# A change to a kernel

A Trainium2 kernel in raw Bass. Each change is traced through the code before it is run; then its result is given, and at the end why.

## The inputs

From the reference program:

~~~python
D_MODEL = 1024
BATCH = 1
SEQ = 512
DEPTH = 2
HEAD_DIM = 64
D_FF = 4 * D_MODEL
RMS_EPS = 1e-6
RWKV_HEADS = 8
RWKV_WIDTH = RWKV_HEADS * HEAD_DIM
RWKV_DECAY_LORA = 64
RWKV_A_LORA = 64
RWKV_GATE_LORA = 128
RWKV_GN_EPS = 6.4e-4
RWKV_SIZES = (RWKV_WIDTH, RWKV_WIDTH, RWKV_WIDTH, RWKV_DECAY_LORA, RWKV_A_LORA, RWKV_GATE_LORA)
RWKV_COLS = sum(RWKV_SIZES)
GDN_HEADS = 8
GDN_WIDTH = GDN_HEADS * HEAD_DIM
GDN_CONV = 4
GDN_CHUNK = 64
GDN_SIZES = (3 * GDN_WIDTH, GDN_HEADS, GDN_HEADS, GDN_WIDTH)
GDN_COLS = sum(GDN_SIZES)
EVEN_COLS = RWKV_COLS + GDN_COLS
EVEN_MIX_WIDTH = RWKV_WIDTH + GDN_WIDTH
DSA_HEADS = 8
DSA_KV_HEADS = 2
DSA_GROUP = DSA_HEADS // DSA_KV_HEADS
DSA_WIDTH = DSA_HEADS * HEAD_DIM
IDX_HEADS = 8
IDX_DIM = 64
DSA_TOPK_MAX = 256
DSA_Q_BLOCK = 128
MOBA_HEADS = 8
MOBA_WIDTH = MOBA_HEADS * HEAD_DIM
MOBA_BLOCK = 256
MOBA_TOPK = 3
MOBA_Q_BLOCK = 32
ODD_COLS = sum(ODD_SIZES)
ODD_MIX_WIDTH = DSA_WIDTH + MOBA_WIDTH
~~~

The reference program's inputs, by name, type and shape:

~~~text
x: float32 [1, 512, 1024]
norm1_g: float32 [2, 1024]
norm2_g: float32 [2, 1024]
mlp_w1: float32 [2, 1024, 4096]
mlp_w2: float32 [2, 4096, 1024]
ev_w_in: float32 [1, 1024, 3856]
ev_w_out: float32 [1, 1024, 1024]
rwkv_mu: float32 [1, 1792]
rwkv_w0: float32 [1, 512]
rwkv_w2: float32 [1, 64, 512]
rwkv_a0: float32 [1, 512]
rwkv_a2: float32 [1, 64, 512]
rwkv_g2: float32 [1, 128, 512]
rwkv_k_k: float32 [1, 512]
rwkv_k_a: float32 [1, 512]
rwkv_r_k: float32 [1, 8, 64]
rwkv_lnx_w: float32 [1, 512]
rwkv_lnx_b: float32 [1, 512]
gdn_conv_w: float32 [1, 4, 1536]
gdn_a_log: float32 [1, 8]
gdn_dt_bias: float32 [1, 8]
gdn_norm_w: float32 [1, 64]
od_w_in: float32 [1, 1024, 2888]
od_w_out: float32 [1, 1024, 1024]
dsa_q_norm: float32 [1, 64]
dsa_k_norm: float32 [1, 64]
idx_k_ln_w: float32 [1, 64]
idx_k_ln_b: float32 [1, 64]
moba_q_norm: float32 [1, 64]
moba_k_norm: float32 [1, 64]
~~~

## The kernel

This version passes the check below. Parts that the changes do not touch are left out, as marked.

~~~python
from contextlib import ExitStack, contextmanager
import numpy as np
import concourse.bass as bass
from concourse import mybir
F32 = mybir.dt.float32
F32R = mybir.dt.float32r
I32 = mybir.dt.int32
ALU = mybir.AluOpType
ACT = mybir.ActivationFunctionType
AX = mybir.AxisListType
P = 128
SEQ = 512
D = 1024
DFF = 4096
HD = 64
KT = D // P
TT = SEQ // P
W = SEQ
NH = 8
PAIRS = NH // 2
# ... lines 21 to 25 left out
USLOT = UW + NH
# ... lines 27 to 42 left out
        self.eng, self.sem, self.n, self.loops = eng, sem, 0, []
# ... lines 44 to 64 left out
def trunk_kernel(nc, a, out):
    ctx = ExitStack()
    with ctx:
        def sem(name):
            return ctx.enter_context(nc.semaphore(name))
        ARENA, PARTS = 53000, 28224
        X_HI, PW_HI, X_LO = 6696, 12968, 46704
        with nc.sbuf_tensor("below_x_hi", [P, X_HI], F32), nc.sbuf_tensor("x_hi", [P, KT, W], F32R) as PH, \
                nc.sbuf_tensor("below_pw", [P, PW_HI - X_HI - KT * W], F32), \
                nc.sbuf_tensor("pw_hi", [P, 3, KT, P], F32R) as PWH, nc.sbuf_tensor("pw_lo", [P, 3, KT, P], F32R) as PWL:
            pass
        lower = ctx.enter_context(nc.sbuf_tensor("lower", [P, PARTS], F32))
        with nc.sbuf_tensor("below_x_lo", [P, X_LO - PARTS], F32), nc.sbuf_tensor("x_lo", [P, KT, W], F32R) as PL:
# ... lines 78 to 82 left out
        AH, AL, HL, HH = (parts(n_, 1, KT, W)[:, 0] for n_ in ("a_hi", "a_lo", "h_lo", "h_hi"))
        WH, WL = parts("w_hi", 2, KT, USLOT), parts("w_lo", 2, KT, USLOT)
        ps = ctx.enter_context(nc.psum_tensor("ps", [P, 8, 512], F32))
        bank = [ps[:, i, :] for i in range(8)]
# ... lines 87 to 101 left out
        XT = grid(carve(KT * W), KT, W)
        o_const = carve(4 * P)
        CONST = flat(o_const, 4 * P)
        IDENT, ONES, HEADS2, INCL = (flat(o_const + i * P, P) for i in range(4))
# ... lines 106 to 123 left out
        BETA, GLOG, GTMP, GCUM = by_chunk(NH), by_chunk(NH), by_chunk(NH), by_chunk(NH)
# ... lines 125 to 149 left out
        XIN = grid(o_gqkv, TT, D)
        PR, PR2 = flat(o_z, P), flat(o_z + P, P)
        SQ = [None] + [grid(o_ring + 4 * W, KT, W)] * 3
# ... lines 153 to 158 left out
        JUNK, DIAG, ABF = flat(o_g, D), flat(o_bon, W), flat(o_gqkv + 8 * W, W)
        SQ_KK, SQ_GQ = [SQ_KKS[:, c * W:(c + 1) * W] for c in range(4)], [Z[:, c, :] for c in range(4)]
        SQ_GK = [WA, GD, G2, LW2]
        HALVES = (slice(0, HD), slice(HD, P))
# ... lines 163 to 214 left out
        RSW = [flat(o_score + 4 * W + i * P, P) for i in range(3)]
        assert o_score + 4 * W + 3 * P <= PARTS
        OUTT = grid(work, TT, D)
# ... lines 218 to 227 left out
        bank_filled, bank_read = sem("bank_filled"), sem("bank_read")
# ... lines 229 to 247 left out
        q_out, q_m1, q_m2 = [71, 214], [80, 223], [88, 231]
# ... lines 249 to 253 left out
        q_fin = 287
        VIW = P + NH
        u_out, u_mlp = [0, 48], [4, 52]
        u_ikv, u_iq, u_kv, u_dq, u_mq, u_mk, u_mv = 36, 37, 39, 40, 42, 44, [46, 47]
        (dma_gain, dma_par, dma_late, dma_out, ident, consts, squares, rms, h_ready, topk_rounds,
         pads_zero, lora_shifted, lora_act, conv_out, conv_used, kk_ready, sq_grp, rs_grp, bonus_in, gate_in, gate_ln,
         glog_ready, gcum_ready, l0_dve, l0_act, mix_ready, h1_ready, h_hi, h_lo, mix_hi, mix_lo, hi_ready,
         lo_ready, h1_sq, h1_hi, sq_sum, p_filled, pw_hi, pw_lo, p_hi, p_lo, token_sq, diag_ready) = (sem(n) for n in (
             "dma_gain dma_par dma_late dma_out ident consts squares rms h_ready topk_rounds "
# ... lines 263 to 269 stand in the diff
        (f_grow, f_kt, f_vr, f_vg, f_btok, f_ktok, f_kk, f_bd, f_kd, f_mkv, f_ks, f_u, f_y,
         f_qs, f_sr, f_sg, f_or, f_og, f_tr, f_tg) = (sem(n) for n in (
             "f_grow f_kt f_vr f_vg f_btok f_ktok f_kk f_bd f_kd f_mkv f_ks f_u f_y "
             "f_qs f_sr f_sg f_or f_og f_tr f_tg").split())
        (e_diff, e_dn, e_up, e_ra, e_kb, e_gtri, e_dsub, e_dt, r_kt, r_vr, r_vg, r_btok, r_ktok,
         r_kk, r_lt, r_rbm, r_kd, r_mkv, r_x1, r_ks, r_u, r_y, r_rs, e_state, e_og, e_oc,
         e_sqg, e_sqr, e_var, e_ln, e_rstd, e_on, r_tr, r_tg) = (sem(n) for n in (
             "e_diff e_dn e_up e_ra e_kb e_gtri e_dsub e_dt r_kt r_vr r_vg r_btok r_ktok "
             "r_kk r_lt r_rbm r_kd r_mkv r_x1 r_ks r_u r_y r_rs e_state e_og e_oc "
             "e_sqg e_sqr e_var e_ln e_rstd e_on r_tr r_tg").split())
        (inv_m, inv_q0, inv_x, inv_xm, inv_y, inv_t, inv_q, inv_done) = (sem(n) for n in (
# ... lines 281 to 290 stand in the diff
        VALUES, SUMS = 7, 6
        def slope(b, p):
            return float(np.float32(2.0) ** np.float32(-0.5 * (2 * (b % PAIRS * 2 + p) + b // PAIRS + 1)))
        MIXED = (4, 5, 6, 7, 0, 1, 2, 3)
        LAST_OR, SPARE = 2, (2, 0)
        def sums_to(n):
            return (0, 0, KT - 1, 2 * KT - 4, 3 * KT - 5)[n]
        def rows_of(n):
            return n % TT, slice((n % TT) * P, (n % TT + 1) * P), P * (n % TT + 1)
# ... lines 300 to 307 left out
        x_rows = a["x"][0].rearrange("(t p) d -> p t d", p=P)
# ... lines 309 to 311 left out
        def _(sp):
            def rows(dst, vec):
                sp.dma_start(dst, vec).then_inc(dma_par, 16)
            def parameters():
# ... lines 316 to 327 left out
                for dst, vec in ((ALOG, a["gdn_a_log"].broadcast_to([P, NH])),
                                 (DTB, a["gdn_dt_bias"].broadcast_to([P, NH])),
                                 (LW2[0:HD, :], a["rwkv_w2"][0]), (LW2[HD:P, :], a["rwkv_a2"][0]),
                                 (G2, a["rwkv_g2"][0])):
                    sp.dma_start(dst, vec).then_inc(dma_late, 16)
            for u, (_, _, col, w) in enumerate(tiles):
                if u >= 2:
# ... lines 335 to 341 stand in the diff
                if u >= 2:
                    sp.wait_ge(lo_ready, dyn + (u - 1))
            def load_raw(u, cols, at=0):
                sp.dma_start(RAW[:, u % 2, :, at:at + cols.shape[-1]], kmaj(cols))\
                  .then_inc(raw_full[u % 2], 16)
            def w_out(l):
# ... lines 348 to 351 left out
            def mlp(l):
                w1, w2 = a["mlp_w1"][l], a["mlp_w2"][l].rearrange("(r p) n -> p r n", p=P)
                with sp.Fori(0, 4) as i:
                    for v in range(8):
                        u = u_mlp[l] + v
# ... lines 357 to 359 left out
                        else:
                            sp.dma_start(RAW[:, u % 2, :, 0:UW], w2[:, bass.ds(i * 8, 8), (v - 4) * UW:(v - 3) * UW])\
                              .then_inc(raw_full[u % 2], 16)
            sp.wait_ge(inv_done, 2 * TT)
            sp.wait_ge(f_mkv, TT)
# ... lines 365 to 367 left out
            for half in range(2):
                load_raw(u_ikv, od[:, OD_IK:OD_IK + HD], at=half * HD)
# ... lines 370 to 377 left out
            for g in range(2):
                for half in range(2):
                    load_raw(u_kv, od[:, OD_K + g * HD:OD_K + (g + 1) * HD], at=(2 * g + half) * HD)
            for u0, col in ((u_dq, 0), (u_mq, OD_MQ), (u_mk, OD_MQ + 512)):
                for v in range(2):
                    columns(u0 + v, col + v * UW)
            for v in range(2):
                columns(u_mv[v], OD_MV + v * UW)
# ... lines 386 to 394 stand in the diff
                if q >= 8:
                    pe.wait_ge(bank_read, dyn + (q - 7))
                return bank[q % 8]
            def keep_busy(o, n):
                for _ in range(n):
                    pe.matmul(o, ONES, CONST, start=True, stop=True)
            def norm(n):
                o = take(q_norm[n])
                pe.wait_ge(sq_sum, sums_to(n + 1))
                pe.matmul(o[:, :], ONES, SQ[n][:, 0, :], start=True, stop=False)
                for k in range(KT - 2, KT):
                    pe.wait_ge(squares, KT * (n - 1) + k + 1)
                    mm = pe.matmul(o[:, :], ONES, SQ[n][:, k, :], start=False, stop=(k == KT - 1))
                mm.then_inc(bank_filled, 1)
            def products(o, pairs, waits=None):
                n_ = len(pairs)
                for i_, (k, wh, wl, xh, xl) in enumerate(pairs):
                    if waits is not None:
                        waits[0](k)
                    pe.matmul(o, wh, xh, start=(i_ == 0), stop=False)
                    pe.matmul(o, wl, xh, start=False, stop=False)
                for i_, (k, wh, wl, xh, xl) in enumerate(pairs):
                    if waits is not None:
                        waits[1](k)
                    mm = pe.matmul(o, wh, xl, start=False, stop=(i_ == n_ - 1))
                return mm
            def bank_of(q):
                if q >= 8:
                    pe.wait_ge(p_read[readers[q - 8]], p_reads(q - 8))
                return bank[q % 8]
            def tile(u):
# ... lines 426 to 428 left out
                products(o[0:w, :], [(k, PWH[:, u % 3, k, 0:w], PWL[:, u % 3, k, 0:w], PH[:, k, :], PL[:, k, :])
                                     for k in range(KT)]).then_inc(p_filled, 1)
            def first_tiles():
# ... lines 432 to 438 left out
                for u in range(2):
                    for k in range(KT):
                        pe.wait_ge(p_read[0], p_reads(pq["x"] + k))
                        mm = pe.matmul(o[u], PWH[:, u, k, :], PL[:, k, :], start=False, stop=(k == KT - 1))
                    mm.then_inc(p_filled, 1)
            def head_sums0(name, squared):
                for c in range(4):
                    pe.matmul(bank_of(pq[name] + c), HEADS2, squared[c], start=True, stop=True).then_inc(p_filled, 1)
            pe.wait_ge(ident, 1)
# ... lines 448 to 455 stand in the diff
                mm.then_inc(p_filled, 1)
            first_tiles()
            o = bank_of(pq["norm"])
            pe.wait_ge(diag_ready, 1)
            for i in range(TT):
                mm = pe.matmul(o[:, i * P:(i + 1) * P], ONES, DIAG[:, i * P:(i + 1) * P], start=True, stop=True)
            mm.then_inc(p_filled, 1)
            o = bank_of(pq["par1"])
            pe.wait_ge(dma_par, 16 * (N_PAR - 2))
            pe.transpose(o[:, 0:NPC], PR[0:NPC, :], IDENT[0:NPC, 0:NPC])
            pe.transpose(o[:, P:P + 7], PR2[0:7, :], IDENT[0:7, 0:7]).then_inc(p_filled, 1)
# ... lines 467 to 469 left out
            pe.wait_ge(p_read[0], p_reads(pq["ab"]))
            for i in range(TT):
                mm = pe.transpose(o[:, 16 * i:16 * i + 16], ABF[0:16, i * P:(i + 1) * P], IDENT[0:16, 0:16])
            mm.then_inc(p_filled, 1)
# ... lines 474 to 491 left out
            for part in HALVES:
                for i, rows in enumerate(HALVES):
                    mm = pe.matmul(o[part, 64 + 32 * i:96 + 32 * i], HEADS2[:, rows], wide(GLOG),
                                   start=True, stop=True)
            mm.then_inc(p_filled, 1)
# ... lines 497 to 515 left out
            pe.wait_ge(p_read[0], p_reads(pq["Z"]))
            def turn(b, src, done):
                for j in range(PAIRS):
                    mm = pe.transpose(bank[b][:, j * P:(j + 1) * P], src[:, j, :], IDENT)
                mm.then_inc(done, 1)
            def toks(s, k):
                return slice(s * P + k * HD, s * P + (k + 1) * HD)
            def head_products(s, b, lhs, span, done):
                two = span.rearrange("p (a n) -> p a n", a=2)
                for j in range(PAIRS):
                    for k, first in ((0, 0), (1, 0), (0, 1), (1, 1)):
# ... lines 527 to 529 left out
                        mm = pe.matmul(ps[HALVES[k], b + p, j * P:(j + 1) * P].rearrange("p (a t) -> p a t", a=2),
                                       lhs[part, j, toks(s, k)], two[part, :, at:at + HD], start=True, stop=True)
                mm.then_inc(done, 1)
            def both_halves(b, mats, vals, start):
                for h_ in range(NH):
                    j, q = h_ // 2, h_ % 2
                    for part in HALVES:
                        mm = pe.matmul(ps[part, b, h_ * HD:(h_ + 1) * HD], mats[part, j, q, :], vals[part, j, q, :],
                                       start=(start and h_ == 0), stop=True, skip_group_check=True)
                return mm
            def one_half(k, b, mats, vals):
                part = HALVES[k]
                for h_ in range(NH):
                    j, q = h_ // 2, h_ % 2
                    mm = pe.matmul(ps[part, b, h_ * HD:(h_ + 1) * HD], mats[part, j, q, :], vals[part, j, q, :],
                                   start=True, stop=True)
                return mm
            def by_state(s, k, col, lhs, state, b=4):
                for j in range(PAIRS):
                    for p in range(2):
                        mm = pe.matmul(ps[HALVES[k], b + p, col + j * HD:col + (j + 1) * HD],
                                       lhs[HALVES[p], j, toks(s, k)], state[HALVES[p], j, :], start=True, stop=True)
                return mm
# ... lines 553 to 619 left out
            def state_sums(s, k, reads_above=True):
# ... lines 621 to 623 left out
                def outer(b, lhs, rhs, start):
                    for j in range(PAIRS):
                        for p in range(2):
                            mm = pe.matmul(ps[HALVES[p], b, j * HD:(j + 1) * HD], lhs[part, j, p, :],
                                           rhs[part, j, p, :], start=(start and j == 0), stop=True,
                                           skip_group_check=True)
                    return mm
# ... lines 631 to 635 left out
            def half_added(k, b, mats, vals):
                part = HALVES[k]
                for h_ in range(NH):
                    j, q = h_ // 2, h_ % 2
                    mm = pe.matmul(ps[part, b, h_ * HD:(h_ + 1) * HD], mats[part, j, q, :], vals[part, j, q, :],
                                   start=False, stop=True, skip_group_check=True)
                return mm
# ... lines 643 to 720 left out
            pe.wait_ge(bank_read, Q0)
            pe.sem_inc(bank_filled, Q0)
            def split_unit(u, q, xh, xl, dyn_u=0, dyn_q=0, waits=None, ks=tuple(range(KT))):
                pe.wait_ge(lo_ready, dyn_u + (u + 1))
                for b in range(2):
                    cols = slice(b * P, (b + 1) * P)
                    products(take(q + b, dyn_q)[:, :],
                             [(k, WH[:, u % 2, k, cols], WL[:, u % 2, k, cols], xh[:, k, :], xl[:, k, :])
                              for k in ks], waits if b == 0 else None).then_inc(bank_filled, 1)
# ... lines 730 to 735 stand in the diff
                        split_unit(u_mlp[l] + v, q_m1[l] + 2 * v, AH, AL, i * 8, i * 16)
                    hidden = (lambda k: pe.wait_ge(h1_hi, i * 8 + (32 * l + k + 1)),
                              lambda k: pe.wait_ge(h1_ready, i * 8 + (32 * l + 4 + k + 1)))
                    for v in range(4):
                        split_unit(u_mlp[l] + 4 + v, q_m2[l] + 2 * v, HH, HL, i * 8, i * 16,
                                   hidden if v == 0 else None)
                n, u = 2 * l + 1, u_mlp[l]
                pe.wait_ge(lo_ready, u + 1)
                sums, tile0, tile1 = take(q_norm[n]), take(q_m1[l]), take(q_m1[l] + 1)
                for k in range(KT):
                    pe.wait_ge(h_hi, KT * (n - 1) + k + 1)
                    for b, o in enumerate((tile0, tile1)):
                        cols = slice(b * P, (b + 1) * P)
                        pe.matmul(o[:, :], WH[:, u % 2, k, cols], AH[:, k, :], start=(k == 0), stop=False)
                        pe.matmul(o[:, :], WL[:, u % 2, k, cols], AH[:, k, :], start=False, stop=False)
                pe.wait_ge(sq_sum, sums_to(n + 1))
                pe.matmul(sums[:, :], ONES, SQ[n][:, 0, :], start=True, stop=True).then_inc(bank_filled, 1)
                for b, o in enumerate((tile0, tile1)):
                    cols = slice(b * P, (b + 1) * P)
                    for k in range(KT):
                        pe.wait_ge(h_lo, KT * (n - 1) + k + 1)
                        mm = pe.matmul(o[:, :], WH[:, u % 2, k, cols], AL[:, k, :], start=False,
# ... lines 758 to 765 stand in the diff
                mlp(l)
            projected(0, HH, HL, (lambda k: pe.wait_ge(mix_hi, MIXED.index(k) + 1),
                                  lambda k: pe.wait_ge(mix_lo, MIXED.index(k) + 1)), MIXED)
            norm(2)
            keep_busy(take(q_norm[2] + 1)[:, :], 5)
            u = u_ikv
            pe.wait_ge(lo_ready, u + 1)
            products(take(q_ik)[:, :], [(k, WH[:, u % 2, k, 0:P], WL[:, u % 2, k, 0:P], HH[:, k, :],
                                         HL[:, k, :]) for k in range(KT)], normed_split(2)).then_inc(bank_filled, 1)
            def token_major(o, i, wh, wl):
                rows = slice(i * P, (i + 1) * P)
                return products(o, [(k, HH[:, k, rows], HL[:, k, rows], wh[:, k, :], wl[:, k, :])
                                    for k in range(KT)])
            for v in range(2):
                o = take(q_v + v)
                for i in range(2):
                    mm = token_major(o[:, i * VIW:(i + 1) * VIW], 2 * v + i, WH[:, u % 2, :, P:USLOT],
                                     WL[:, u % 2, :, P:USLOT])
                mm.then_inc(bank_filled, 1)
            def unit_tile(u, b, q):
                cols = slice(b * P, (b + 1) * P)
                pe.wait_ge(lo_ready, u + 1)
                products(take(q)[:, :], [(k, WH[:, u % 2, k, cols], WL[:, u % 2, k, cols], HH[:, k, :], HL[:, k, :])
                                         for k in range(KT)]).then_inc(bank_filled, 1)
            def mv(v):
                u = u_mv[v]
                pe.wait_ge(lo_ready, u + 1)
                for i in range(TT):
                    token_major(take(q_mv[v * TT + i])[:, 0:UW], i, WH[:, u % 2, :, 0:UW],
                                WL[:, u % 2, :, 0:UW])\
                        .then_inc(bank_filled, 1)
            def index_products(i):
                for hh in range(NH):
                    p, j = hh % 2, hh // 2
                    pe.matmul(take(q_idx[(i - 1) * NH + hh])[:, 0:P * (i + 1)],
                              L1[p * HD:(p + 1) * HD, 16 + j, i * P:(i + 1) * P],
                              L1[p * HD:(p + 1) * HD, 20, 0:P * (i + 1)],
                              start=True, stop=True).then_inc(bank_filled, 1)
            pe.wait_ge(bank_read, q_ik + 1)
            pe.matmul(take(q_ikm)[:, :], HEADS2, L1[:, 20, :], start=True, stop=True).then_inc(bank_filled, 1)
            split_unit(u_iq, q_iq[0], HH, HL)
            pe.wait_ge(n_sq, 1)
            pe.matmul(take(q_ikv)[:, :], HEADS2, SQ1[0][:, 0, :], start=True, stop=True).then_inc(bank_filled, 1)
            split_unit(u_iq + 1, q_iq[2], HH, HL)
            pe.wait_ge(n_used, 1)
            pe.wait_ge(bank_read, q_iq[3] + 1)
# ... lines 812 to 815 left out
            def head_sums(n, q, x):
                pe.wait_ge(n_sq, n)
                for t in range(x.shape[1]):
                    pe.matmul(take(q + t)[:, :], HEADS2, x[:, t, :], start=True, stop=True)\
                        .then_inc(bank_filled, 1)
            for v in range(2):
                split_unit(u_dq + v, q_dq[2 * v], HH, HL)
            head_sums(2, q_k2n, SQK)
            split_unit(u_mq, q_mq[0], HH, HL)
            head_sums(3, q_dqn, SQ1[0])
            split_unit(u_mq + 1, q_mq[2], HH, HL)
            split_unit(u_mk, q_mk[0], HH, HL)
            head_sums(4, q_mqn, SQ1[1])
            split_unit(u_mk + 1, q_mk[2], HH, HL)
# ... lines 830 to 833 left out
            pe.wait_ge(bank_read, q_out[1])
            def scores(n):
                i, rows, wdt = rows_of(n)
                b = n // TT
                for p in range(2):
                    if n >= 2:
                        pe.wait_ge(at_z, 2 * (n - 2) + p + 1)
                    part = slice(p * HD, (p + 1) * HD)
                    pe.matmul(bank[n % 2 * 2 + p][:, 0:wdt], L1[part, b, rows], L1[part, 8 + b, 0:wdt],
                              start=True, stop=True).then_inc(at_qk, 1)
            def turned(n):
                i, rows, wdt = rows_of(n)
                for p in range(2):
                    pe.wait_ge(at_p, 2 * n + p + 1)
                    if n >= 1:
                        pe.wait_ge(at_pt[p], n)
                    for s in range(i + 1):
                        mm = pe.transpose(bank[4 + p][:, s * P:(s + 1) * P],
                                          ZB[n % NZ][:, p, s * P:(s + 1) * P], IDENT)
                    mm.then_inc(at_t, 1)
            def values(b):
                if b >= 1:
                    pe.wait_ge(at_pv, b)
                for p in range(2):
                    pe.wait_ge(at_pt[p], TT * (b + 1))
                for s in range(TT):
                    for p in range(2):
                        mm = pe.matmul(bank[VALUES][p * HD:(p + 1) * HD, s * P:W],
# ... lines 862 to 864 left out
                mm.then_inc(at_o, 1)
            def row_sums(n):
                i, rows, _ = rows_of(n)
                pe.wait_ge(at_rw, n + 1)
                if i == 0 and n >= TT:
                    pe.wait_ge(at_rb, n // TT)
                mm = pe.transpose(bank[SUMS][:, rows], RSW[n % 3], IDENT)
                mm.then_inc(at_rs, 1)
# ... lines 873 to 880 left out
                    if n > LAG:
                        row_sums(n - LAG - 1)
                    if n - LAG >= TT and (n - LAG) % TT == 0:
                        values((n - LAG) // TT - 1)
            row_sums(STEPS - 1)
            values(2 * PAIRS - 1)
# ... lines 887 to 900 stand in the diff
            def filled(q, dyn=0):
                act.wait_ge(bank_filled, dyn + (q + 1))
            def src(q):
                return bank[q % 8]
# ... lines 905 to 911 stand in the diff
                    act.activation(SQ[n][:, k, :], XT[:, k, :], ACT.Square).then_inc(squares, 1)
                    if n % 2 == 1:
                        act.activation(AH[:, k, :], XT[:, k, :], ACT.Copy,
                                       scale=pc("norm2", n // 2 * KT + k)).then_inc(h_hi, 1)
                    between(k)
                filled(q_norm[n])
                act.wait_ge(bank_read, q_norm[n])
                act.activation(RS[n], src(q_norm[n])[:, :], ACT.Ln, bias=RMS_EPS, scale=1.0 / D)\
                   .then_inc(bank_read, 1)
                act.wait_ge(bank_read, q_norm[n] + 1)
                act.activation(RS[n], RS[n], ACT.Exp, scale=-0.5).then_inc(rms, 1)
            def weight_hi(u, dyn=0, q_done=None, dyn_q=0):
                act.wait_ge(raw_full[u % 2], dyn + raw_count(u))
                if q_done is not None:
                    filled(q_done, dyn_q)
                w = unit_cols(u)
                act.activation(WH[:, u % 2, :, 0:w], RAW[:, u % 2, :, 0:w], ACT.Copy).then_inc(hi_ready, 1)
            def h_split(n):
                for k in range(KT):
                    act.wait_ge(h_ready, k + 1)
                    act.activation(HH[:, k, :], SQ[n][:, k, :], ACT.Copy).then_inc(h_hi, 1)
            def tile_hi(u):
# ... lines 934 to 937 left out
                act.activation(PWH[:, u % 3, :, 0:w], PRAW[:, u % 2, :, 0:w], ACT.Copy).then_inc(pw_hi, 1)
            def inverse_norm(name, squared):
                q = pq[name]
                for c in range(4):
                    act.wait_ge(p_filled, q + c + 1)
                    act.activation(squared[c], bank[(q + c) % 8], ACT.Ln, bias=1e-6).then_inc(p_read[1], 1)
                act.wait_ge(p_read[1], p_reads(q + 3))
# ... lines 945 to 951 left out
            def silu0(i):
                act.wait_ge(p_read[0], p_reads(tile_q[15 + i]))
                act.activation(GQKV[:, i, :], GQKV[:, i, :], ACT.Silu).then_inc(conv_used, 1)
            tile_hi(0)
            act.wait_ge(p_read[0], p_reads(pq["par0"]))
            for k in range(KT):
                act.wait_ge(p_filled, pq["x"] + k + 1)
                act.activation(PH[:, k, :], bank[(pq["x"] + k) % 8], ACT.Copy, scale=pc("norm1", k)).then_inc(p_hi, 1)
                if k == 3:
                    tile_hi(1)
            for i in range(TT):
                act.activation(JUNK, XIN[:, i, :], ACT.Square, accum_out=SSQ[:, i:i + 1]).then_inc(token_sq, 1)
# ... lines 964 to 967 left out
            act.activation(RS[0], bank[q % 8], ACT.Ln, bias=RMS_EPS, scale=1.0 / D).then_inc(p_read[1], 1)
            act.wait_ge(p_read[1], p_reads(q))
# ... lines 970 to 972 left out
            for x in range(len(tiles)):
                if x + 3 < len(tiles):
                    tile_hi(x + 3)
                if x == 1:
                    act.wait_ge(p_read[0], p_reads(pq["lora0"]))
                    act.activation(WA[0:HD, :], WA[0:HD, :], ACT.Tanh).then_inc(lora_act, 1)
                if x == 2:
                    act.wait_ge(p_read[0], p_reads(pq["lora1"]))
# ... lines 981 to 987 left out
                if x == 6:
                    for c in range(4):
                        for i, (dst, bias) in enumerate(((BON, "w0"), (B, "a0"))):
                            q = pq["wa"] + 2 * c + i
                            act.wait_ge(p_filled, q + 1)
                            act.activation(dst[:, c, :], bank[q % 8], ACT.Sigmoid, bias=pc(bias, c))\
                               .then_inc(p_read[1], 1)
                if x == 7:
                    for c in range(4):
                        q = pq["g"] + c
                        act.wait_ge(p_filled, q + 1)
                        act.activation(G[:, c, :], bank[q % 8], ACT.Copy).then_inc(p_read[1], 1)
# ... lines 1000 to 1002 left out
                if x == 15:
# ... lines 1004 to 1010 left out
                    last.then_inc(p_read[1], 1)
# ... lines 1012 to 1041 left out
            def token_rows(s):
# ... lines 1043 to 1045 left out
                act.activation(flat4(VR[s % 2]), bank[0], ACT.Copy).then_inc(r_vr, 1)
                act.wait_ge(f_vg, s + 1)
                act.activation(flat4(VG[s % 2]), bank[1], ACT.Copy).then_inc(r_vg, 1)
# ... lines 1049 to 1051 left out
                act.activation(flat4(BTOK[s % 2]), bank[2], ACT.Copy).then_inc(r_btok, 1)
                act.wait_ge(f_ktok, s + 1)
                act.activation(flat4(KTOK[s % 2]), bank[3], ACT.Copy).then_inc(r_ktok, 1)
# ... lines 1055 to 1157 left out
            def mlp(l):
                def quarter(i, units):
                    for v in range(8):
                        if v < 4:
                            for b in (2 * v, 2 * v + 1):
                                sq = SQT[:, b % 4, :]
                                act.wait_ge(bank_read, i * 16 + (q_m1[l] + b + 1))
                                act.activation(sq, sq, ACT.Square).then_inc(h1_sq, 1)
                                act.wait_ge(h1_sq, i * 8 + (32 * l + b + 1))
                                act.activation(HH[:, b, :], sq, ACT.Copy).then_inc(h1_hi, 1)
                        if v < units:
                            weight_hi(u_mlp[l] + 2 + v, i * 64, q_m1[l] + 2 * v + 1, i * 16)
                with act.Fori(0, 3) as i:
                    quarter(i, 8)
                quarter(3, 6)
            for k in MIXED:
                act.wait_ge(mix_ready, 2 * TT - 1 if k >= 4 else 2 * TT)
                act.activation(HH[:, k, :], (R if k < 4 else GQ)[:, k % 4, :], ACT.Copy).then_inc(mix_hi, 1)
# ... lines 1176 to 1183 left out
            def evacuate(q, tile):
                filled(q)
                act.activation(L1[:, tile, :], src(q)[:, :], ACT.Copy).then_inc(bank_read, 1)
            evacuate(q_ik, 20)
            for v in range(2):
                filled(q_v + v)
                for i in range(2):
                    vin = src(q_v + v)[:, i * VIW:i * VIW + P].rearrange("p (g d) -> p g d", g=2)
                    act.activation(VALL[:, 2 * v + i, 0:512].rearrange("p (g r d) -> p g r d", g=2, r=4),
                                   vin.unsqueeze(2).broadcast_to([P, 2, 4, HD]), ACT.Copy)
                act.activation(IW[:, 2 * v:2 * v + 2, :],
                               src(q_v + v)[:, 0:2 * VIW].rearrange("p (i c) -> p i c", i=2)[:, :, P:VIW],
                               ACT.Copy, scale=float(NH) ** -0.5).then_inc(bank_read, 1)
# ... lines 1197 to 1199 left out
            act.wait_ge(bank_read, q_ikm + 1)
# ... lines 1201 to 1203 left out
            def mv(v):
                for i in range(TT):
                    q = q_mv[v * TT + i]
                    filled(q)
                    act.activation(VALL[:, i, 512 + v * UW:512 + (v + 1) * UW],
                                   src(q)[:, 0:UW], ACT.Copy).then_inc(bank_read, 1)
            def inverse_rms(q, x):
                for c in range(x.shape[1]):
                    filled(q + c)
                    act.activation(x[:, c, :], src(q + c)[:, :], ACT.Ln, bias=RMS_EPS,
                                   scale=1.0 / HD).then_inc(bank_read, 1)
                act.wait_ge(bank_read, q + x.shape[1])
# ... lines 1216 to 1221 left out
            for i in range(1, TT):
                for hh in range(NH):
                    filled(q_idx[u])
                    if u >= 4:
                        act.wait_ge(idx_acc, u - 3)
                    act.activation(RT[:, u % 4, 0:P * (i + 1)], src(q_idx[u])[:, 0:P * (i + 1)],
                                   ACT.Relu, scale=float(HD) ** -0.5).then_inc(bank_read, 1)
# ... lines 1229 to 1232 left out
            act.wait_ge(bank_read, q_k[1] + 1)
# ... lines 1234 to 1238 left out
            def squares_of(x, q_last, sq):
                act.wait_ge(bank_read, q_last + 1)
# ... lines 1241 to 1259 left out
            def probs(n):
                i, rows, wdt = rows_of(n)
                if n >= 8:
                    act.wait_ge(at_ri, n - 7)
                for p in range(2):
                    col = n % 8 * 2 + p
                    act.wait_ge(at_z, 2 * n + p + 1)
                    z = ZB[n % NZ][:, p, 0:wdt]
                    act.activation(z, z, ACT.Exp, bias=NMX[:, col:col + 1], scale=-1.0,
                                   accum_out=RSUM[:, col:col + 1]).then_inc(at_p, 1)
            def out_turned(n):
                i, rows, wdt = rows_of(n)
                b = n // TT
                act.wait_ge(at_t, 2 * n + 1)
                if i == 0 and b >= 2:
                    act.wait_ge(at_o, b - 1)
                act.activation(PT[b % 2][0][:, 0:i + 1, rows],
                               bank[4][:, 0:wdt].rearrange("p (s t) -> p s t", t=P),
                               ACT.Copy).then_inc(at_pt[0], 1)
            def sums_out(b):
                act.wait_ge(at_rs, TT * (b + 1))
                if b >= 1:
                    act.wait_ge(at_pv, b)
                act.activation(RB, bank[SUMS][:, :], ACT.Copy).then_inc(at_rb, 1)
            def mixed(b):
                act.wait_ge(at_pv, b + 1)
                act.activation(HH[:, b, :], PV[b % 2], ACT.Copy).then_inc(mix_hi, 1)
# ... lines 1287 to 1291 left out
                    if m > TT and m % TT == 1:
                        sums_out(m // TT - 1)
                    if m > TT and m % TT == 3:
                        mixed(m // TT - 1)
                    out_turned(m)
            sums_out(2 * PAIRS - 1)
            mixed(2 * PAIRS - 1)
# ... lines 1299 to 1308 stand in the diff
            mul, add, sub = ALU.mult, ALU.add, ALU.subtract
            def filled(q, dyn=0):
                dve.wait_ge(bank_filled, dyn + (q + 1))
            def src(q):
                return bank[q % 8]
            dve.sem_inc(h1_ready, 4)
# ... lines 1315 to 1317 left out
            def read0(ins, q):
                ins.then_inc(p_read[0], 1)
                dve.wait_ge(p_read[0], p_reads(q))
            read0(dve.tensor_copy(PC[:, 0:32], filled0(pq["par0"])[:, 0:32]), pq["par0"])
            for k in range(KT):
                o = bank[(pq["x"] + k) % 8]
                dve.wait_ge(p_hi, k + 1)
                dve.tensor_copy(XT[:, k, :], o)
                dve.scalar_tensor_tensor(out=PL[:, k, :], in0=o, scalar=pc("norm1", k), in1=as_f32(PH[:, k, :]),
                                         op0=mul, op1=sub).then_inc(p_read[0], 1)
            dve.wait_ge(token_sq, TT)
            for i in range(TT):
                ins = dve.tensor_scalar(DIAG[:, i * P:(i + 1) * P], IDENT, SSQ[:, i:i + 1], None, mul)
# ... lines 1331 to 1345 left out
            def convolved(name, c, i):
# ... lines 1347 to 1355 left out
                ins.then_inc(p_read[0], 1)
# ... lines 1357 to 1362 left out
            for c, dst in enumerate((WA, GD)):
                _, ins = shifted(dst, "lora%d" % c, 0, 12 + c)
                ins.then_inc(p_read[0], 1)
# ... lines 1366 to 1378 left out
            for i, col in enumerate((DQN, MQN)):
                half = slice(i * PAIRS, (i + 1) * PAIRS)
                dve.tensor_scalar(QW[:, half], QSCALE[:, half], pc2(col), None, mul)
# ... lines 1382 to 1389 left out
            for c in range(4):
                cum = CUM[:, c, :, :].rearrange("p k t -> p (k t)")
                dve.wait_ge(p_read[1], p_reads(pq["wa"] + 2 * c))
# ... lines 1393 to 1398 left out
            dve.wait_ge(p_read[1], p_reads(pq["wa"] + 7))
# ... lines 1400 to 1423 left out
            for c in range(4):
                q = pq["bon"] + c
                dve.tensor_tensor(BON[:, c, :], filled0(q), V[:, c, :], mul).then_inc(p_read[0], 1)
# ... lines 1427 to 1442 left out
            def gated_inputs():
# ... lines 1444 to 1446 left out
                dve.wait_ge(p_read[1], sum(readers))
                dve.sem_inc(bank_read, Q0)
# ... lines 1449 to 1676 left out
            def mlp(l):
                dve.wait_ge(rms, 2 * l + 2)
                def relu(i, b):
                    q = q_m1[l] + b
                    filled(q, i * 16)
                    dve.wait_ge(h1_ready, i * 8 + (32 * l + b + 1))
                    dve.scalar_tensor_tensor(out=SQT[:, b % 4, :], in0=src(q)[:, :], scalar=0.0, in1=RS[2 * l + 1],
                                             op0=ALU.max, op1=mul).then_inc(bank_read, 1)
                def hidden_lo(i, b):
                    dve.wait_ge(h1_hi, i * 8 + (32 * l + b + 1))
                    dve.tensor_tensor(HL[:, b, :], SQT[:, b % 4, :], as_f32(HH[:, b, :]), sub).then_inc(h1_ready, 1)
# ... lines 1688 to 1693 left out
                def add_out(i, k):
                    filled(q_m2[l] + k, i * 16)
                    dve.tensor_tensor(XT[:, k, :], XT[:, k, :], src(q_m2[l] + k)[:, :], add)\
                       .then_inc(bank_read, 1)
                with dve.Fori(0, 3) as i:
# ... lines 1699 to 1710 left out
            filled(q_ikm)
            dve.wait_ge(bank_read, q_ikm)
            dve.scalar_tensor_tensor(out=IK, in0=src(q_ikm)[:, :], scalar=-1.0 / HD, in1=IK,
                                     op0=mul, op1=add).then_inc(ik_centred, 1)
            dve.wait_ge(ik_centred, 1)
            dve.sem_inc(bank_read, 1)
# ... lines 1717 to 1721 left out
            for i in range(1, TT):
                for hh in range(NH):
                    wdt = P * (i + 1)
                    dve.wait_ge(bank_read, q_idx[u] + 1)
# ... lines 1726 to 1737 left out
            with dve.Fori(0, rounds) as r:
# ... lines 1739 to 1774 left out
            def score(n, p):
                i, rows, wdt = rows_of(n)
                b, col = n // TT, n % 8 * 2 + p
                dve.wait_ge(at_qk, 2 * n + p + 1)
                if n >= NZ:
                    dve.wait_ge(at_t, 2 * (n - NZ) + p + 1)
                if n >= 8:
                    dve.wait_ge(at_p, 2 * (n - 8) + p + 1)
                dve.tensor_tensor_reduce(out=ZB[n % NZ][:, p, 0:wdt],
                                         in0=BIAS[:, b // PAIRS, bias_off(i):bias_off(i) + wdt],
                                         in1=bank[n % 2 * 2 + p][:, 0:wdt], scale=slope(b, p), scalar=3.0e38,
                                         op0=add, op1=ALU.min, accum_out=NMX[:, col:col + 1]).then_inc(at_z, 1)
            def out_turned(n):
                i, rows, wdt = rows_of(n)
                b = n // TT
                dve.wait_ge(at_t, 2 * n + 2)
                if i == 0 and b >= 2:
                    dve.wait_ge(at_o, b - 1)
                dve.tensor_copy(PT[b % 2][1][:, 0:i + 1, rows],
                                bank[5][:, 0:wdt].rearrange("p (s t) -> p s t", t=P)).then_inc(at_pt[1], 1)
            def inverse(n):
                cols = slice(n % 8 * 2, n % 8 * 2 + 2)
                dve.wait_ge(at_p, 2 * n + 2)
                if n >= 8:
                    dve.wait_ge(at_rw, n - 7)
                dve.reciprocal(RINV[:, cols], RSUM[:, cols]).then_inc(at_ri, 1)
            def scaled_values(b):
                dve.wait_ge(at_rb, b + 1)
                dve.wait_ge(at_o, b + 1)
                if b >= 2:
                    dve.wait_ge(mix_lo, KT + b - 1)
                dve.tensor_tensor(PV[b % 2], bank[VALUES][:, :], RB, mul).then_inc(at_pv, 1)
# ... lines 1807 to 1811 left out
                    inverse(n - 1)
                m = n - LAG
                if m >= 0:
                    if m > TT and m % TT == 2:
                        scaled_values(m // TT - 1)
                    out_turned(m)
# ... lines 1818 to 1823 stand in the diff
            mul = ALU.mult
            FULL = grid(o_kk, LEVELS, P)
            def select(x, base, pattern, cm, fill, op=ALU.is_ge):
                t.link(pool.affine_select(out=x, in_=x, pattern=pattern, compare_op=op, fill=fill,
                                          base=base, channel_multiplier=cm))
            t.step(pool.memset(IDENT, 0.0))
# ... lines 1830 to 1835 left out
            pool.affine_select(out=IDENT, in_=IDENT, pattern=[[-1, P]], compare_op=ALU.not_equal, fill=1.0,
# ... lines 1837 to 1871 left out
            for part in HALVES:
                t.link(pool.tensor_copy(MERGE[part], FULL[part, :, part]))
                t.link(pool.tensor_copy(INCLC[part], INCL[part, part]))
                t.link(pool.tensor_copy(EYEC[part], IDENT[part, part]))
# ... lines 1876 to 1894 left out
            for s in range(TT):
# ... lines 1896 to 1904 left out
                else:
                    rows = slice(s * P, (s + 1) * P)
                    for j in range(PAIRS):
                        pool.tensor_scalar(BON[:, j, rows], BON[:, j, rows], pc("lnx_b", j), None, ALU.add)\
                            .then_inc(bon_ready, 1)
                    pool.wait_ge(r_rs, 2 * TT)
                    pool.tensor_tensor(QSS, QSS, EG[:, s, :].rearrange("p (j q) -> p j q", q=2).unsqueeze(3)
                                       .broadcast_to([P, PAIRS, 2, HD]), ALU.mult).then_inc(r_qs, 1)
            def weight_lo(u, dyn=0):
                pool.wait_ge(hi_ready, dyn + (u + 1))
                w = unit_cols(u)
                pool.tensor_tensor(WL[:, u % 2, :, 0:w], RAW[:, u % 2, :, 0:w],
                                   as_f32(WH[:, u % 2, :, 0:w]), ALU.subtract)\
                    .then_inc(lo_ready, 1)
            def weights(first, last):
                with pool.Fori(0, (last - first) // 2) as i:
# ... lines 1921 to 1940 left out
            def wide_sums(n):
                col = n % 8 * 2
                pool.wait_ge(at_ri, n + 1)
                if n >= 3:
                    pool.wait_ge(at_rs, n - 2)
                pool.tensor_copy(RSW[n % 3].rearrange("p (q v) -> p q v", q=2),
                                 RINV[:, col:col + 2].unsqueeze(2).broadcast_to([P, 2, HD])).then_inc(at_rw, 1)
            def mixed_lo(b):
                pool.wait_ge(mix_hi, KT + b + 1)
                pool.tensor_tensor(HL[:, b, :], PV[b % 2], as_f32(HH[:, b, :]), ALU.subtract).then_inc(mix_lo, 1)
# ... lines 1951 to 1957 left out
            weights(u_out[1] + 2, u_mlp[1] + 32)
# ... lines 1959 to 1979 left out
~~~

## The check

Each version is built for the chip and then run in the instruction-level simulator with its race detector on. The run must end, and the outputs must be finite and agree with the reference within bounds. A version can fail by a data race, a semaphore race, a deadlock, NaN or inf, wrong values, a read of memory that it has not written, or a refusal by the build. The simulator fills memory that was never written with NaN and refuses most reads of bytes that still belong to an earlier tile.

## Change 1, to the kernel above

~~~diff
--- before.py
+++ after.py
@@ -263,7 +263,7 @@
              "pads_zero lora_shifted lora_act conv_out conv_used kk_ready sq_grp rs_grp bonus_in gate_in gate_ln "
              "glog_ready gcum_ready l0_dve l0_act mix_ready h1_ready h_hi h_lo mix_hi mix_lo hi_ready "
              "lo_ready h1_sq h1_hi sq_sum p_filled pw_hi pw_lo p_hi p_lo token_sq diag_ready").split())
-        dma_x, p_read = [sem("dma_x0"), sem("dma_x1")], [sem("p_read_dve"), sem("p_read_act")]
+        dma_x, p_read = [sem(f"dma_x{i}") for i in range(4)], [sem("p_read_dve"), sem("p_read_act")]
         pr_full = [sem("pr_full0"), sem("pr_full1")]
         raw_full = [sem("raw_full0"), sem("raw_full1")]
         act_step, dve_step, pool_step = sem("act_step"), sem("dve_step"), sem("pool_step")
@@ -281,10 +281,10 @@
             "inv_m inv_q0 inv_x inv_xm inv_y inv_t inv_q inv_done").split())
         LAST = LEVELS - 1
         (n_sq, n_rs, n_used, ik_centred, dist_ready, idx_acc, idx_masked,
-         r_rss, r_qs, bon_ready, at_qk, at_z, at_p, at_ri, at_t, at_rw, at_rs, at_rb, at_o, at_pv) = (
+         fin_turned, fin_act, fin_dve, r_rss, r_qs, bon_ready, at_qk, at_z, at_p, at_ri, at_t, at_rw, at_rs, at_rb, at_o, at_pv) = (
              sem(n) for n in (
                  "n_sq n_rs n_used ik_centred dist_ready idx_acc idx_masked "
-                 "r_rss r_qs bon_ready at_qk at_z at_p at_ri at_t at_rw at_rs at_rb at_o at_pv").split())
+                 "fin_turned fin_act fin_dve r_rss r_qs bon_ready at_qk at_z at_p at_ri at_t at_rw at_rs at_rb at_o at_pv").split())
         at_pt = [sem("at_pt_act"), sem("at_pt_dve")]
         STEPS = 2 * PAIRS * TT
         LAG = 2
@@ -335,7 +335,9 @@
                     sp.wait_ge(pw_lo, u - 1)
                 sp.dma_start(PRAW[:, u % 2, :, 0:w], kmaj(ev[:, col:col + w])).then_inc(pr_full[u % 2], 16)
                 if u == 0:
-                    sp.dma_start(XIN[:, :, 0:512], x_rows[:, :, 0:512]).then_inc(dma_x[0], 16)
+                    for i in (0, 2):
+                        cols = slice(i * 256, (i + 1) * 256)
+                        sp.dma_start(XIN[:, :, cols], x_rows[:, :, cols]).then_inc(dma_x[i], 16)
                 if u == 1:
                     parameters()
             def unit(u, dyn=0):
@@ -386,9 +388,12 @@
             w_out(1)
             mlp(1)
             for i in range(TT):
-                sp.wait_ge(bank_read, q_fin + 2 * i + 2)
-                sp.dma_start(out[0, i * P:(i + 1) * P, :], OUTT[:, i, :]).then_inc(dma_out, 16)
-            sp.wait_ge(dma_out, 16 * TT)
+                sp.wait_ge(fin_act, i + 1)
+                sp.dma_start(out[0, i * P:(i + 1) * P, 0:512], OUTT[:, i, 0:512]).then_inc(dma_out, 16)
+            for i in (1, 3):
+                sp.wait_ge(fin_dve, i // 2 + 1)
+                sp.dma_start(out[0, i * P:(i + 1) * P, 512:D], OUTT[:, i, 512:D]).then_inc(dma_out, 16)
+            sp.wait_ge(dma_out, 16 * 2 * TT)
         @block.tensor
         def _(pe):
             def take(q, dyn=0):
@@ -448,8 +453,8 @@
             pe.wait_ge(dma_gain, 32)
             pe.transpose(bank_of(pq["par0"])[:, 0:32], PR[0:32, :], IDENT[0:32, 0:32]).then_inc(p_filled, 1)
             for k in range(KT):
-                if k % 4 == 0:
-                    pe.wait_ge(dma_x[k // 4], 16)
+                if k % 2 == 0:
+                    pe.wait_ge(dma_x[k // 2], 16)
                 o = bank_of(pq["x"] + k)
                 for i in range(TT):
                     mm = pe.transpose(o[:, i * P:(i + 1) * P], XIN[:, i, k * P:(k + 1) * P], IDENT)
@@ -730,6 +735,17 @@
             def normed_split(n):
                 return (lambda k: pe.wait_ge(h_hi, KT * (n - 1) + k + 1),
                         lambda k: pe.wait_ge(h_lo, KT * (n - 1) + k + 1))
+            def turned_tiles(half, tiles_):
+                for b in tiles_:
+                    k = 4 * half + b
+                    pe.wait_ge(bank_read, 48 + q_m2[1] + k + 1)
+                    if half == 1 and b == 0:
+                        pe.wait_ge(fin_act, TT)
+                    for i in range(TT):
+                        mm = pe.transpose(bank[(q_m2[1] + i) % 8][:, b * P:(b + 1) * P],
+                                          XT[:, k, i * P:(i + 1) * P], IDENT)
+                        if b == 3:
+                            mm.then_inc(fin_turned, 1)
             def mlp(l):
                 def quarter(i, first):
                     for v in range(first, 4):
@@ -758,8 +774,27 @@
                                        stop=(k == KT - 1))
                     mm.then_inc(bank_filled, 1)
                 quarter(0, 1)
-                with pe.Fori(1, 4) as i:
+                if l == 0:
+                    with pe.Fori(1, 4) as i:
+                        quarter(i, 0)
+                    return
+                with pe.Fori(1, 3) as i:
                     quarter(i, 0)
+                for v in range(4):
+                    split_unit(u_mlp[l] + v, q_m1[l] + 2 * v, AH, AL, 24, 48)
+                hidden = (lambda k: pe.wait_ge(h1_hi, 24 + (32 * l + k + 1)),
+                          lambda k: pe.wait_ge(h1_ready, 24 + (32 * l + 4 + k + 1)))
+                for v in range(3):
+                    split_unit(u_mlp[l] + 4 + v, q_m2[l] + 2 * v, HH, HL, 24, 48, hidden if v == 0 else None)
+                turned_tiles(0, range(4))
+                u = u_mlp[l] + 7
+                pe.wait_ge(lo_ready, 24 + (u + 1))
+                for b in range(2):
+                    cols = slice(b * P, (b + 1) * P)
+                    products(take(q_m2[l] + 6 + b, 48)[:, :],
+                             [(k, WH[:, u % 2, k, cols], WL[:, u % 2, k, cols], HH[:, k, :], HL[:, k, :])
+                              for k in range(KT)]).then_inc(bank_filled, 1)
+                    turned_tiles(1, range(2) if b == 0 else range(2, 4))
             def projected(l, xh, xl, waits, ks):
                 for v in range(4):
                     split_unit(u_out[l] + v, q_out[l] + 2 * v, xh, xl, waits=waits if v == 0 else None, ks=ks)
@@ -887,14 +922,6 @@
             pe.wait_ge(at_rb, 2 * PAIRS)
             projected(1, HH, HL, (lambda k: pe.wait_ge(mix_hi, KT + k + 1),
                                   lambda k: pe.wait_ge(mix_lo, KT + k + 1)), range(KT))
-            pe.wait_ge(bank_read, q_fin)
-            for i in range(TT):
-                for half_ in range(2):
-                    o = take(q_fin + 2 * i + half_)
-                    for b in range(4):
-                        mm = pe.transpose(o[:, b * P:(b + 1) * P],
-                                          XT[:, half_ * 4 + b, i * P:(i + 1) * P], IDENT)
-                    mm.then_inc(bank_filled, 1)
         @block.scalar
         def _(act):
             t = Tally(act, act_step)
@@ -905,7 +932,9 @@
             for i, name in enumerate(("norm1_g", "norm2_g")):
                 act.dma_start(PR[16 * i:16 * i + 16, :], a[name].rearrange("l (c p) -> (l c) p", p=P))\
                    .then_inc(dma_gain, 16)
-            act.dma_start(XIN[:, :, 512:D], x_rows[:, :, 512:D]).then_inc(dma_x[1], 16)
+            for i in (1, 3):
+                cols = slice(i * 256, (i + 1) * 256)
+                act.dma_start(XIN[:, :, cols], x_rows[:, :, cols]).then_inc(dma_x[i], 16)
             def norm(n, ready, between=lambda k: None):
                 for k in range(KT):
                     act.wait_ge(bank_read, ready + k + 1)
@@ -1299,10 +1328,14 @@
             weight_hi(u_out[1] + 1)
             norm_and_weights(1, 3)
             mlp(1)
-            for i in range(2 * TT):
-                filled(q_fin + i)
-                act.activation(OUTT[:, i // 2, (i % 2) * 512:(i % 2 + 1) * 512],
-                               src(q_fin + i)[:, :], ACT.Copy).then_inc(bank_read, 1)
+            for i in range(TT):
+                act.wait_ge(fin_turned, i + 1)
+                act.activation(OUTT[:, i, 0:512], src(q_m2[1] + i)[:, :], ACT.Copy).then_inc(fin_act, 1)
+            for i in (0, 2):
+                act.wait_ge(fin_turned, TT + i + 1)
+                act.activation(OUTT[:, i, 512:D], src(q_m2[1] + i)[:, :], ACT.Copy).then_inc(fin_act, 1)
+                act.wait_ge(fin_act, TT + i // 2 + 1)
+                act.dma_start(out[0, i * P:(i + 1) * P, 512:D], OUTT[:, i, 512:D]).then_inc(dma_out, 16)
         @block.vector
         def _(dve):
             t = Tally(dve, dve_step)
@@ -1818,6 +1851,9 @@
             scaled_values(2 * PAIRS - 1)
             residual(1)
             mlp(1)
+            for i in (1, 3):
+                dve.wait_ge(fin_turned, TT + i + 1)
+                dve.tensor_copy(OUTT[:, i, 512:D], src(q_m2[1] + i)[:, :]).then_inc(fin_dve, 1)
         @block.gpsimd
         def _(pool):
             t = Tally(pool, pool_step)
~~~

### Trace

1. The hunks in order.
- `dma_x` grows from two semaphores to four.
- `fin_turned`, `fin_act` and `fin_dve` are new.
- SP loads XIN columns in 256-wide chunks 0 and 2.
- The SP tail stores OUTT in halves. It waits on `fin_act` and `fin_dve`, and `dma_out` must reach 16·2·TT.
- PE waits for `dma_x[k // 2]` at even k.
- `turned_tiles` transposes XT into `bank[(q_m2[1] + i) % 8]`.
- PE `mlp(1)` runs its last quarter unrolled, with transposes between the tiles.
- The old PE output block with `take(q_fin ...)` goes.
- ACT loads chunks 1 and 3.
- The ACT tail copies six half rows and issues two stores.
- The DVE tail copies two half rows.

2. Input chunks. Chunk i covers columns 256i to 256i+255. Tile k reads columns 128k to 128k+127, so k = 0,1 need chunk 0, k = 2,3 chunk 1, and k = 6,7 chunk 3. Each semaphore has exactly one DMA of +16, and `wait_ge(dma_x[k // 2], 16)` therefore means the whole chunk landed, which matches the full-count rule of the Trainium skill's DMA page. ACT's later read of XIN for `token_sq` follows `p_filled` waits for all eight tiles, each filled after PE's chunk waits. Closed.

3. Loop numbers of the unrolled quarter. `Fori(1, 3)` covers i = 1, 2; the rest uses 24 = 3·8 and 48 = 3·16. With `q_m1[1]` = 223 and `q_m2[1]` = 231, the last quarter's first-layer tiles are 271..278 and its second-layer tiles 279..286. The old `q_fin` = 287 agrees. The hidden waits keep 24 + 32 + k + 1 and 24 + 32 + 4 + k + 1. Units 48..54 go through `split_unit` (`u_mlp[1]` is 52, so literally 52..58), and the last is u = 59 with `lo_ready` ≥ 84. The counts hold.

4. Banks of tiles 279..286. 279 mod 8 = 7, so k = 0..7 sit in banks 7, 0, 1, 2, 3, 4, 5, 6. `turned_tiles` writes `(231 + i) % 8` = 7, 0, 1, 2, the banks that hold second-layer tiles k = 0..3.

5. Question: are all four of those banks read before the first transposes? For half 0, b = 0, k = 0, the wait is `bank_read` ≥ 48 + 231 + 0 + 1 = 280. DVE's `add_out` reads `src(q_m2[l] + k)` and increments once per tile, so 280 means tile 279, bank 7, was read. Tile 280 in bank 0 needs 281, tile 281 in bank 1 needs 282, tile 282 in bank 2 needs 283. Yet the inner `for i in range(TT)` writes columns 0:128 of all four banks before the b = 1 wait. For i = 1 PE writes bank 0 while DVE may still be reading it in `add_out(3, 1)`, or may not have begun. The same holds for i = 2 and i = 3.

6. Test whether an earlier PE wait covers it. The last `take` before the call is q = 236 with dyn 48: `bank_read` ≥ 48 + 229 = 277. The `lo_ready` waits go back through `hi_ready` to `weight_hi`, whose `filled` wait is on bank_filled, not on a read. The hidden waits reach `h1_ready` for `hidden_lo`, which concerns first-layer tiles. ACT's waits on `bank_read` in its quarter are for first-layer tiles up to 223 + 7 + 48 + 1 = 279. No printed chain gives 283.

7. Could other increments of `bank_read` make 280 mean more? In this stretch the printed increments come from DVE's `relu` and `add_out`; ACT has none in `mlp`. The threshold scheme counts one per tile, so fewer tiles than four are guaranteed. DVE's order of calls in the last quarter is left out, but a reordering of `add_out` would only weaken the guarantee.

8. How likely is an actual overlap in time? Tiles 283 and 284 cost PE 48 wide matmuls after tile 282 fills, so DVE has usually read all four by then and the values would probably be right. Time is not an order, however: DVE's read of banks 0, 1, 2 and PE's write share banks and bytes with no semaphore between. The Trainium skill's PSUM page says two engines must be kept apart per bank and quadrant, and a collision raises an error rather than stalling.

9. Half 1. `fin_act` ≥ 4 is waited at b = 0, and ACT's four copies of banks 7, 0, 1, 2 precede it. XT tiles 4..7 wait for 284..287. The last two products use banks 5 and 6, with takes 278 and 279. Bank reuse here is fully ordered.

10. `fin_turned`. The b = 3 transposes give +1 per i, so 1..4 in half 0 and 5..8 in half 1. ACT waits for i + 1, then 5 and 7; DVE waits for 6 and 8. PE finishes in program order, so each value names its bank. Source XT tile k was written by the `add_out` that the wait covers.

11. Output stores. `fin_act` rises 1..4 for the left halves, then 5 and 6 for rows 0 and 2, which ACT awaits before its own DMA. `fin_dve` is 1 and 2 for rows 1 and 3. `dma_out` gets 4 + 2 + 2 = 8 DMAs, 128 in total, equal to the final wait. No cycle: ACT's left copies need only half 0 of PE, whose inputs need only DVE.

12. OUTT is now written before PE's last unit finishes. It is `grid(work, TT, D)`; the value of `work` and whatever shares it are left out, so an overlap with RAW or the like is undecided.

13. Ranking. The only fault found is step 5: PE overwrites banks 0, 1 and 2 after a wait that proves only bank 7 was read. It holds on every schedule as a missing order, and a checker of ordering should report it. Wrong values would need DVE to lag well behind. The forecast is a data race on PSUM; the doubt is whether the detector credits increments that had already happened when PE waited.

Verdict before the run: it fails with a data race (chance of passing: 27 in 100).

### Result

The version failed with a data race.

~~~text
PsumBankConflict: PSUM bank conflict (core 0): PE WRITE(ps) and the earlier DVE READ(ps) both use PSUM bank 0, partitions 0-31, and nothing orders them: the earlier instruction is DVE instruction #1034 and engine PE is only synchronized with DVE instructions through #1033.
Prior Instruction I-11667 : DVE TensorTensor wait:S[bank_filled]>=281 out=[dt.float32@lower_set+512:[[28224, 128], [1, 512]]] in=[dt.float32@lower_set+512:[[28224, 128], [1, 512]], dt.float32@ps_set:[[4096, 128], [1, 512]]] op=AluOpType.add  update:S[bank_read]++1
Current Instruction I-8160 :  PE Matmult out=[dt.float32@ps_set:[[4096, 128], [1, 128]]] in=[dt.float32@lower_set+4096:[[28224, 128], [1, 128]], dt.float32@lower_set+128:[[28224, 128], [1, 128]]] start_tensor_calc=True stop_tensor_calc=True is_transpose=True tile_size=(128, 128) tile_position=(0, 0) 
~~~

## Trying a fix

Step 5 found it: the PE write is the i = 1 transpose into bank 0, the unordered DVE read is `add_out` of tile 280, waiting `bank_filled` ≥ 281. The first transposes must wait for 283; raising `turned_tiles`' own wait covers banks 7, 0, 1 and 2.

~~~diff
--- before.py
+++ after.py
@@ -739,5 +739,5 @@
                 for b in tiles_:
                     k = 4 * half + b
-                    pe.wait_ge(bank_read, 48 + q_m2[1] + k + 1)
+                    pe.wait_ge(bank_read, 48 + q_m2[1] + max(k + 1, TT))
                     if half == 1 and b == 0:
                         pe.wait_ge(fin_act, TT)
~~~

The first half now waits for 48 + 231 + 4 = 283 before any transpose, so all four target banks have been read; the second half keeps 284 to 287. No new deadlock: the old code reached 283 at b = 3 with no PE product in between. The remaining doubt is OUTT, written before the last unit ends, over space whose sharing is left out. A pass is likely. Chance of passing: 83 in 100.

The patched version passed the check.

The pass confirms that a wait of 283 orders the four bank reads before the first transposes; the patched version was not run on a chip. The patch cures the fault. It gives up only the overlap of the earliest transposes with the adds of tiles 280 to 282; the unrolled quarter and the split stores stay. The doubt about OUTT, which rested on left-out lines, is settled for the simulator.

## Why change 1 failed

The deciding rule, from the Trainium skill's page on PSUM, is that two engines need an order per bank and quadrant. The wait followed the source tile k, while the writes need four destination banks free. Before the change, `pe.wait_ge(bank_read, q_fin)` stood ahead of every output transpose. By that page an overlap on a chip raises an error and can corrupt the read; the failing version was not run on a chip.

The trace in hindsight. The forecast of a data race was right, and step 5 decided it. Step 3 has one false phrase, "units 48..54", put right in its own parenthesis: seven units from `u_mlp[1]` = 52 are 52..58. The other deciding counts recompute: 277 for the last earlier take, 284 to 287 for half 1, and 128 for `dma_out`. Step 8's view that values would "probably be right" was a guess about time, and no run shows it. Step 12 rested on left-out lines; the patched version keeps the same OUTT writes and passed, which settles that doubt for the simulator. Step 13's doubt about credited increments is settled too: the checker credited the DVE instructions only through #1033, the last one that the wait had counted.

To carry over. When TensorE writes move ahead of a full drain and one wait stands before writes to several PSUM banks, find the last access of another engine to each destination bank, in the quadrants written, and check that the waits before each write cover it, besides the source tile.
